# A change to a kernel

A Trainium2 kernel in raw Bass. Each change is traced through the code before it is run; then its result is given, and at the end why.

## The inputs

From the reference program:

~~~python
D_MODEL = 1024
BATCH = 1
SEQ = 256
DEPTH = 2
ROPE_THETA = 10000.0
NORM_EPS = 1e-6
Q_BLOCK = 128
MOBA_HEADS = 8
MOBA_HEAD_DIM = 64
MOBA_BLOCK = 256
MOBA_TOPK = 3
MOBA_Q_CHUNK = 32
DIFF_HEADS = 4
DIFF_HEAD_DIM = 64
DIFF_V_DIM = 2 * DIFF_HEAD_DIM
MOBA_W = MOBA_HEADS * MOBA_HEAD_DIM
DIFF_QK_W = DIFF_HEADS * 2 * DIFF_HEAD_DIM
DIFF_V_W = DIFF_HEADS * DIFF_V_DIM
EVEN_IN = 3 * MOBA_W + 2 * DIFF_QK_W + DIFF_V_W
EVEN_MIX = MOBA_W + DIFF_V_W
EVEN_SPLITS = (MOBA_W, 2 * MOBA_W, 3 * MOBA_W, 3 * MOBA_W + DIFF_QK_W, 3 * MOBA_W + 2 * DIFF_QK_W)
MLA_HEADS = 16
MLA_Q_RANK = 256
MLA_KV_RANK = 128
MLA_NOPE = 64
MLA_ROPE = 32
MLA_V = 64
ODD_IN = MLA_Q_RANK + MLA_KV_RANK + MLA_ROPE
ODD_MIX = MLA_HEADS * MLA_V
N_GROUPS = 4
EXPERTS_PER_GROUP = 8
N_EXPERTS = N_GROUPS * EXPERTS_PER_GROUP
EXPERT_TOPK = 2
EXPERT_FF = 256
N_EVEN = (DEPTH + 1) // 2
N_ODD = DEPTH // 2
kernel_name = "hybrid_moba_diffattn_mla_hiermoe"
_drawn_inputs = setup_inputs
def setup_inputs(seed: int = 0) -> dict:
    key = jax.random.key(seed)
    ks = jax.random.split(key, 32)
    D = D_MODEL
    def nrm(k, shape, scale):
        return jax.random.normal(k, shape, jnp.float32) * scale
    return {
        "x": nrm(ks[0], (BATCH, SEQ, D), 1.0),
        "attn_norm": 1.0 + nrm(ks[1], (DEPTH, D), 0.02),
        "ev_w_in": nrm(ks[2], (N_EVEN, D, EVEN_IN), D ** -0.5),
        "ev_lambda_q1": nrm(ks[3], (N_EVEN, DIFF_HEAD_DIM), 0.1),
        "ev_lambda_k1": nrm(ks[4], (N_EVEN, DIFF_HEAD_DIM), 0.1),
        "ev_lambda_q2": nrm(ks[5], (N_EVEN, DIFF_HEAD_DIM), 0.1),
        "ev_lambda_k2": nrm(ks[6], (N_EVEN, DIFF_HEAD_DIM), 0.1),
        "ev_subln": 1.0 + nrm(ks[7], (N_EVEN, DIFF_V_DIM), 0.02),
        "ev_w_out": nrm(ks[8], (N_EVEN, EVEN_MIX, D), EVEN_MIX ** -0.5),
        "od_w_in": nrm(ks[9], (N_ODD, D, ODD_IN), D ** -0.5),
        "od_q_norm": 1.0 + nrm(ks[10], (N_ODD, MLA_Q_RANK), 0.02),
        "od_kv_norm": 1.0 + nrm(ks[11], (N_ODD, MLA_KV_RANK), 0.02),
        "od_w_q_up": nrm(ks[12], (N_ODD, MLA_Q_RANK, MLA_HEADS * (MLA_NOPE + MLA_ROPE)), MLA_Q_RANK ** -0.5),
        "od_w_kv_up": nrm(ks[13], (N_ODD, MLA_KV_RANK, MLA_HEADS * (MLA_NOPE + MLA_V)), MLA_KV_RANK ** -0.5),
        "od_w_out": nrm(ks[14], (N_ODD, ODD_MIX, D), ODD_MIX ** -0.5),
        "ffn_norm": 1.0 + nrm(ks[15], (DEPTH, D), 0.02),
        "moe_w_group": nrm(ks[16], (DEPTH, D, N_GROUPS), D ** -0.5),
        "moe_b_group": nrm(ks[17], (DEPTH, N_GROUPS), 0.01),
        "moe_w_expert": nrm(ks[18], (DEPTH, D, N_EXPERTS), D ** -0.5),
        "moe_b_expert": nrm(ks[19], (DEPTH, N_EXPERTS), 0.01),
        "moe_w_gate": nrm(ks[20], (DEPTH, N_EXPERTS, D, EXPERT_FF), D ** -0.5),
        "moe_w_up": nrm(ks[21], (DEPTH, N_EXPERTS, D, EXPERT_FF), D ** -0.5),
        "moe_w_down": nrm(ks[22], (DEPTH, N_EXPERTS, EXPERT_FF, D), EXPERT_FF ** -0.5),
        "final_norm": 1.0 + nrm(ks[23], (D,), 0.02),
    }
def setup_inputs(seed=0):
    import zlib
    import numpy as np
    out = dict(_drawn_inputs(seed))
    spreads = {}
    factors = {'ev_lambda_q2': 8.0,
     'od_q_norm': 5.362,
     'od_kv_norm': 2.848,
     'moe_b_group': 3.764,
     'moe_b_expert': 3.341,
     'final_norm': 2.904}
    for name, (base, spread) in spreads.items():
        noise = np.random.default_rng([zlib.crc32(name.encode()), seed]).standard_normal(out[name].shape)
        drawn = base * np.exp(spread * noise) if base else spread * noise
        out[name] = __import__('jax').numpy.asarray(drawn.astype(out[name].dtype))
    for name, factor in factors.items():
        out[name] = (out[name] * factor).astype(out[name].dtype)
    return out
~~~

## The kernel

This version passes the check below. Parts that the changes do not touch are left out, as marked.

~~~python
import math
from contextlib import ExitStack
import concourse.bass as bass
from concourse import mybir
F32 = mybir.dt.float32
I32 = mybir.dt.int32
U32 = mybir.dt.uint32
ALU = mybir.AluOpType
ACT = mybir.ActivationFunctionType
AX = mybir.AxisListType
P = 128
EPS = 1e-6
# ... lines 13 to 16 left out
def trunk(nc, x, attn_norm, ev_w_in, ev_lambda_q1, ev_lambda_k1, ev_lambda_q2, ev_lambda_k2, ev_subln, ev_w_out,
          od_w_in, od_q_norm, od_kv_norm, od_w_q_up, od_w_kv_up, od_w_out, ffn_norm, moe_w_group, moe_b_group,
          moe_w_expert, moe_b_expert, moe_w_gate, moe_w_up, moe_w_down, final_norm, rope_tab, out):
    _, S, D = x.shape
    T = S // P
    C = D // P
    LAYERS = attn_norm.shape[0]
    NG = moe_w_group.shape[2]
    NE = moe_w_expert.shape[2]
# ... lines 26 to 28 left out
    QUARTS = NE // LANES
    HD = ev_lambda_q1.shape[1]
    HALF = HD // 2
# ... lines 32 to 43 left out
    with ctx:
        def sb(name, shape, dt=F32):
            return ctx.enter_context(nc.sbuf_tensor(name, shape, dt))
        def sem(name):
            return ctx.enter_context(nc.semaphore(name))
        ps = [ctx.enter_context(nc.psum_tensor(f"ps{i}", [P, 512], F32)) for i in range(8)]
        UNIT = 2 * 2 * C * FF
# ... lines 51 to 56 left out
        stream_raw = [weights[:, 3, UNIT // 2 * h:UNIT // 2 * (h + 1)] for h in range(2)]
# ... lines 58 to 62 left out
        xs = sb("xs", [P, T, D])
        hT = sb("hT", [P, C, S])
        oT = hT
        vh = sb("vh", [P, T, D])
        hp = vh
        scr = sb("scr", [P, 3072])
# ... lines 69 to 75 stand in the diff
        xgT = scr[:, 0:C * P].rearrange("p (c s) -> p c s", c=C)
        ysb = scr[:, 0:D]
        hid = scr[:, 1024:1280].rearrange("p (c f) -> p c f", c=FC)
        hidT = scr[:, 1280:1536].rearrange("p (c s) -> p c s", c=FC)
# ... lines 80 to 85 left out
        gain = sb("gain", [P, D])
# ... lines 87 to 91 left out
        ident = sb("ident", [P, P])
        tri = sb("tri", [P, P])
        ones = sb("ones", [P, P])
        wr = sb("wr", [P, C, NG + NE])
        br = sb("br", [P, LAYERS, NG + NE])
        gcol = sb("gcol", [P, 2 * LAYERS, C])
# ... lines 98 to 106 left out
        before = sb("before", [1, QUARTS + 1, QUARTS])
        bounds = sb("bounds", [1, LAYERS, QUARTS + 2], I32)
        st = sb("st", [P, 144])
        ss, ms, rstd = st[:, 0:2], st[:, 2:4], st[:, 4:6]
# ... lines 111 to 125 left out
        lg, lge, routed, second = (rt[:, T * NE * k:T * NE * (k + 1)].rearrange("p (t e) -> p t e", t=T)
                                   for k in range(4))
        best = rt[:, 4 * T * NE:6 * T * NE].rearrange("p (t k e) -> p t k e", t=T, k=2)
        lgp = sb("lgp", [P, T, 8])[:, :, :]
# ... lines 130 to 135 left out
        exceeds = scr[0:1, 1024:1024 + 8 * QUARTS].rearrange("p (q m) -> p q m", m=8)
        cnt_ge = scr[0:1, 1408:1408 + (QUARTS + 1) * QUARTS].rearrange("p (k q) -> p k q", q=QUARTS)
        def bc(ap, shape, axis):
# ... lines 139 to 145 stand in the diff
        dn_loaded = [sem("down_loaded_even"), sem("down_loaded_odd")]
        gain_loaded, wr_loaded, wr_ready = sem("gain_loaded"), sem("wr_loaded"), sem("wr_ready")
        early_loaded = sem("early_loaded")
        consts, kzero, ident_made = sem("consts"), sem("kzero"), sem("ident_made")
# ... lines 150 to 152 left out
        xr = [[sem(f"x_ready{n}_{t}") for t in range(T)] for n in N5]
        xT_ready = sem("xT_ready")
        hT_ready = sem("hT_ready")
        ss_ready = sem("ss_ready")
        rec_ready = sem("rec_ready")
        rstd_ready = sem("rstd_ready")
        xT_act = [sem(f"xT_act{l}") for l in range(LAYERS)]
        z_ready, z_roped, v_ready = sem("z_ready"), sem("z_roped"), sem("v_ready")
        zrT_ready, qk_evac = sem("zrT_ready"), sem("qk_evac")
        L2 = range(LAYERS)
# ... lines 163 to 167 left out
        pT_evac = sem("pT_evac")
        pv_done = sem("pv_done")
        oT_evac = sem("oT_evac")
        sso_ready, mso_ready, rso_ready = sem("sso_ready"), sem("mso_ready"), sem("rso_ready")
        on_ready, onT_ready, lam_sum, lam_exp = sem("on_ready"), sem("onT_ready"), sem("lam_sum"), sem("lam_exp")
        wo_ready = sem("wo_ready")
# ... lines 174 to 178 left out
        lg_ready = [sem(f"logits_ready{i}") for i in L2]
# ... lines 180 to 185 left out
        hp_ready = [sem(f"hp_ready{i}") for i in L2]
        bounds_ready = [sem(f"bounds_ready{i}") for i in L2]
        pick_made = [sem(f"pick_made{i}") for i in L2]
        pick_ready = [sem(f"pick_ready{i}") for i in L2]
        xg_ready = [[sem(f"xg_ready{i}_{h}") for h in range(2)] for i in L2]
        xgT_a = [sem(f"xgT_act{i}") for i in L2]
        xgT_d = [sem(f"xgT_dve{i}") for i in L2]
        cT = [sem(f"comb_transposed{i}") for i in L2]
        comb_sb = [sem(f"comb_sb{i}") for i in L2]
        a_done = [sem(f"gate_up_done{i}") for i in L2]
        silu_done = [sem(f"silu_done{i}") for i in L2]
# ... lines 197 to 205 stand in the diff
        v_items = [2 * n + t for n in (2, 5) for t in range(T)]
        proj0 = []
# ... lines 208 to 220 left out
                rest = rest[2:] if r > 2 else rest[1:]
        proj1 += rest
# ... lines 223 to 228 stand in the diff
            if layer == 1 or s < 8:
                return s
# ... lines 231 to 236 stand in the diff
        gate_dram = moe_w_gate.rearrange("l e (p c) f -> l e p (c f)", c=C)
        up_dram = moe_w_up.rearrange("l e (p c) f -> l e p (c f)", c=C)
        down_dram = moe_w_down.rearrange("l e (p c) n -> l e p (c n)", c=FC)
        def jobs_of(eng, l, q):
            _, pair = nc.values_load_multi_w_load_instructions(
                bounds[0:1, l, bass.ds(q, 2)], engines=[eng.engine], min_val=0, max_val=8 * QUARTS)
            return pair
        def load_router(eng, l):
            eng.dma_start(wr[:, :, 0:NG], moe_w_group[l].rearrange("(p c) g -> p c g", c=C)).then_inc(wr_loaded, 16)
            eng.dma_start(wr[:, :, NG:], moe_w_expert[l].rearrange("(p c) g -> p c g", c=C)).then_inc(wr_loaded, 16)
        block = ctx.enter_context(nc.Block())
        @block.sync
        def _(sp):
            def load_stream(slot, dst, src):
                sp.dma_start(dst, src).then_inc(stream_loaded[slot], 16)
            def load_gu(l, q, part, parity, experts=range(2)):
                for e in experts:
                    for k, w in enumerate((gate_dram, up_dram)):
                        sp.dma_start(w_gu[:, GU_AT[parity][part], e, k].rearrange("p c f -> p (c f)"),
                                     w[l, q * LANES + 2 * part + e]).then_inc((gua_loaded, gub_loaded)[part][parity], 16)
# ... lines 257 to 260 left out
            w_in = ev_w_in[0].rearrange("(p c) n -> p c n", c=C)
            w_in_sb = [s.rearrange("p (c n) -> p c n", c=C) for s in stream_raw]
# ... lines 263 to 274 stand in the diff
                    load_gu(0, 0, 0, 0, (1,))
                    sp.dma_start(gain[:, :], ffn_norm[0].partition_broadcast(P)).then_inc(gain_loaded, 16)
# ... lines 277 to 280 left out
            sp.wait_ge(z_ready, 2 * 5)
            load_w_out(0, ev_w_out, 0, 0)
            load_down(0, 0, 0)
            sp.wait_ge(z_ready, 2 * 6)
# ... lines 285 to 287 left out
            def experts(l):
# ... lines 289 to 292 left out
                sp.wait_ge(bounds_ready[l], 1)
                with sp.Fori(0, QUARTS // 2 - 1) as i:
                    for half in range(2):
                        q = 2 * i + 2 + half
                        before_last = jobs_before(l, q - 1)
                        sp.wait_ge(a_done[l], before_last)
                        load_gu(l, q, 0, half)
                        sp.wait_ge(b_done[l], before_last)
                        load_down(l, q - 1, 1 - half)
                        load_gu(l, q, 1, half)
# ... lines 303 to 314 stand in the diff
            sp.wait_ge(b_done[0], jobs_before(0, QUARTS))
            load_down(1, 0, 0)
            sp.wait_ge(qmm_ready, 8)
            load_w_out(1, od_w_out, 0, 1)
            sp.wait_ge(kvmm_ready, len(kv_list))
            load_w_out(1, od_w_out, 1, 0)
            load_router(sp, 1)
            sp.wait_ge(kr_spread, 1)
            sp.dma_start(gain[:, :], ffn_norm[1].partition_broadcast(P)).then_inc(gain_loaded, 16)
            experts(1)
            sp.dma_start(gain[:, :], final_norm.partition_broadcast(P)).then_inc(gain_loaded, 16)
# ... lines 326 to 330 left out
        def _(pool):
# ... lines 332 to 359 left out
                        allow_small_or_imprecise_dtypes=True))
            then(g.memset(thr[:, :, 0:1], -1.0))
# ... lines 362 to 368 stand in the diff
            pool.wait_ge(cT_evac, 1)
            g.tensor_copy(kT1[NOPE:QH, :, :], bc(krT[NOPE:QH, :], [RR, NH1, S], [1])).then_inc(kr_spread, 1)
            pool.wait_ge(kr_spread, 1)
            scale_router(1)
# ... lines 373 to 404 stand in the diff
                    else:
                        pe.wait_ge(z_roped, i + 1)
                        if i >= 2:
                            pe.wait_ge(qk_evac, i - 1)
                        else:
                            pe.wait_ge(hT_ready, 4)
# ... lines 411 to 413 left out
            def attention(l):
                for s in range(NSTEP + 3):
                    if s < NSTEP:
# ... lines 417 to 428 left out
                        else:
                            q, k, K = qT1[:, s, :], kT1[:, s, :], QH
# ... lines 431 to 436 stand in the diff
                        if u >= 2:
                            pe.wait_ge(pT_evac, 12 * l + u - 1)
                        src = prob[(s - 2 - diff(l, s - 2)) % 4]
                        for j in range(3):
                            m = tr(ps[6 + u % 2][:, P * j:P * j + P], src[:, P * j:P * j + P], ident[:, :])
# ... lines 442 to 450 stand in the diff
                            mm(o[:, a:a + P], pT[:, 0:P], v[:, 0, :], start=True, stop=True)
# ... lines 452 to 482 stand in the diff
                    for c in range(C):
                        m = mm(ps[4 + t][:, 0:ODN], hT[:, c, P * t:P * t + P], w[:, c, :],
# ... lines 485 to 497 left out
                for what, i in proj1:
# ... lines 499 to 515 left out
                    if what == "q":
                        if i == 0:
                            pe.wait_ge(stream_loaded[1], 16 * 5)
                        g, t = divmod(i, T)
                        for c in range(2):
                            m = mm(b[:, 0:4 * QH], cqT[:, c, P * t:P * t + P], wq[:, c, 4 * QH * g:4 * QH * g + 4 * QH],
                                   start=(c == 0), stop=(c == 1))
# ... lines 523 to 529 stand in the diff
                    else:
                        for r in range(2):
# ... lines 532 to 549 stand in the diff
                mm(ps[5][:, NE:2 * NE], tri[:, :], routed[:, 1, :], start=False, stop=True)
# ... lines 551 to 556 stand in the diff
                with pe.Fori(0, QUARTS // 2) as i:
                    for half in range(2):
# ... lines 559 to 561 left out
                        with pe.Fori(first, end) as job:
                            pe.wait_ge(pick_ready[l], job + 1)
# ... lines 564 to 584 left out
                            pe.wait_ge(hid_ready[l], job + 1)
# ... lines 586 to 588 left out
                            pe.wait_ge(dn_loaded[half], gen)
                            pe.wait_ge(hidT_sb[l], job + 1)
                            for n in range(2):
                                for c in range(FC):
                                    for e in range(LANES):
                                        m = mm(ps[4 + n][SLOTS * e:SLOTS * e + SLOTS, :],
# ... lines 595 to 601 stand in the diff
                                for t in range(T):
# ... lines 603 to 628 stand in the diff
        def _(act):
            A = nc.scalar.activation
# ... lines 631 to 637 stand in the diff
                    if n in (1, 3):
                        act.wait_ge(xT_ready, 4 * n + 2 * t + 2)
# ... lines 640 to 648 stand in the diff
                        n, t = divmod(i, T)
                        act.wait_ge(z_ready, i + 1)
                        A(vh[:, t, 512 * (n // 5):512 * (n // 5) + 512], ps[4 + i % 4][:, :], ACT.Identity,
                          scale=rstd[:, t:t + 1]).then_inc(v_ready, 1)
                    elif what == "T":
# ... lines 654 to 656 left out
                        src = ps[i % 2][:, :].rearrange("p (b s) -> p b s", b=4)
                        if n % 3 == 0:
                            nc.scalar.copy(qT0[:, b0:b0 + 4, P * t:P * t + P], src).then_inc(qk_evac, 1)
# ... lines 660 to 664 left out
            def attention(l):
                for s in range(NSTEP + 4):
                    if s < NSTEP:
                        act.wait_ge(m_ready, NSTEP * l + s + 1)
                        k = s % 4
                        A(prob[k][:, 0:P], prob[k][:, 0:P], ACT.Exp, bias=nm[:, k, 0:1], scale=SCALE[l],
                          accum_out=sm[:, k, 0:1])
                        A(prob[k][:, P:3 * P], prob[k][:, P:3 * P], ACT.Exp, bias=nm[:, k, 1:2], scale=SCALE[l],
                          accum_out=sm[:, k, 1:2]).then_inc(e_ready, 1)
# ... lines 674 to 682 stand in the diff
                            b = (u - 8) // 2
                            act.wait_ge(pv_done, 12 * l + u + 1)
                            if b:
                                act.wait_ge(sso_ready, b)
                            for j in range(4):
                                m = A(tmp_sin[:, P * j:P * j + P], ps[2 + b][:, P * j:P * j + P], ACT.Square,
                                      accum_out=sso[:, 4 * b + j:4 * b + j + 1])
                            m.then_inc(sso_ready, 1)
                    elif u is not None and u % 2:
# ... lines 692 to 698 stand in the diff
                    act.wait_ge(z1_sb, t + 1)
# ... lines 700 to 704 left out
                A(rs1, ms1, ACT.Sqrt).then_inc(rs1_ready, 1)
                act.wait_ge(cT_ready, 1)
                nc.scalar.copy(krT[NOPE:QH, :], ps[7][NOPE:QH, S:2 * S]).then_inc(cT_evac, 1)
# ... lines 708 to 731 left out
            def experts(l):
                act.wait_ge(bounds_ready[l], 1)
                with act.Fori(0, QUARTS // 2) as i:
                    for half in range(2):
                        q = 2 * i + half
                        first, end = jobs_of(act, l, q)
                        with act.Fori(first, end) as job:
                            act.wait_ge(xg_ready[l][0], job + 1)
                            nc.scalar.copy(xgT[:, 0:4, :].rearrange("p c s -> p (c s)"), ps[4][:, :]
                                           ).then_inc(xgT_a[l], 1)
                            act.wait_ge(a_done[l], job + 1)
                            A(sil, ps[6][:, 0:FF], ACT.Silu).then_inc(silu_done[l], 1)
# ... lines 744 to 759 stand in the diff
            for k, v in enumerate((ev_lambda_q1, ev_lambda_k1, ev_lambda_q2, ev_lambda_k2)):
# ... lines 761 to 764 left out
            for l in L2:
# ... lines 766 to 772 stand in the diff
            attention(0)
            act.wait_ge(mso_ready, 1)
            A(rso, mso, ACT.Sqrt).then_inc(rso_ready, 1)
            for b in range(2):
                act.wait_ge(onT_ready, b + 1)
# ... lines 778 to 796 stand in the diff
            links = [0]
            def link(ins):
                links[0] += 1
                ins.then_inc(chain, 1)
# ... lines 801 to 823 stand in the diff
                V.tensor_tensor(a, src, cos, ALU.mult)
                link(V.tensor_tensor(b, src, sin, ALU.mult))
# ... lines 826 to 832 stand in the diff
                link(i)
                for r, i in enumerate(rope_items):
# ... lines 835 to 840 left out
                    src = ps[4 + i % 4][:, :].rearrange("p (m h) -> p m h", h=HALF)
# ... lines 842 to 889 left out
            def add_residual(l):
                for t in range(T):
                    for n in range(2):
# ... lines 893 to 898 stand in the diff
                link(V.tensor_scalar(ms1[:, :, 1], ss1[:, :, 1], 1.0 / KR, EPS, ALU.mult, ALU.add))
                V.reciprocal(ms1, ms1).then_inc(ms1_ready, 1)
# ... lines 901 to 910 left out
                for i in range(8):
# ... lines 912 to 923 left out
                    sin = bc(rope[:, t, 80:96], [P, 4, 2, RR // 2], [1, 1])
                    rotate(d[:, :, NOPE:].rearrange("p h (k e) -> p h k e", k=2),
# ... lines 926 to 941 stand in the diff
                                               br[:, l, NG:], ALU.mult, ALU.add)
                link(i)
                for t in range(T):
                    i = V.max(top[:, 0, t, :], lgp[:, t, :])
                link(i)
# ... lines 947 to 1038 left out
            V.reciprocal(mso, mso).then_inc(mso_ready, 1)
            dve.wait_ge(rso_ready, 1)
            dve.wait_ge(pT_ready, 12)
            for b in range(2):
                V.tensor_tensor(on[:, 512 * b:512 * b + 512].rearrange("p (i d) -> p i d", i=4),
# ... lines 1044 to 1063 stand in the diff
        "ev_w_out", "od_w_in", "od_q_norm", "od_kv_norm", "od_w_q_up", "od_w_kv_up", "od_w_out", "ffn_norm",
        "moe_w_group", "moe_b_group", "moe_w_expert", "moe_b_expert", "moe_w_gate", "moe_w_up", "moe_w_down",
# ... lines 1066 to 1090 left out
~~~

## The check

Each version is built for the chip and then run in the instruction-level simulator with its race detector on. The run must end, and the outputs must be finite and agree with the reference within bounds. A version can fail by a data race, a semaphore race, a deadlock, NaN or inf, wrong values, a read of memory that it has not written, or a refusal by the build. The simulator fills memory that was never written with NaN and refuses most reads of bytes that still belong to an earlier tile.

## Change 1, to the kernel above

~~~diff
--- before.py
+++ after.py
@@ -69,7 +69,7 @@
         rot = [scr[:, 512 * i:512 * i + 512] for i in range(2)]
         tmp_cos, tmp_sin = scr[:, 1024:1536], scr[:, 1536:2048]
         prob = [scr[:, 384 * i:384 * i + 384] for i in range(4)]
-        probT = [scr[:, 2048 + 384 * i:2432 + 384 * i] for i in range(2)]
+        probT = [scr[:, 2048:2432], scr[:, 2432:2816], scr[:, 1536:1920]]
         junk = [scr[:, D * t:D * t + D] for t in range(T)]
         on = scr[:, 0:D]
         z1 = scr[:, 2048:2048 + T * ODN].rearrange("p (t n) -> p t n", t=T)
@@ -139,7 +139,9 @@
             for a in axis:
                 ap = ap.unsqueeze(a)
             return ap.to_broadcast(shape)
-        x_loaded, smalls_loaded = sem("x_loaded"), sem("smalls_loaded")
+        x_loaded = [sem("x0_loaded"), sem("x1_loaded")]
+        smalls_loaded, w_in_first = sem("smalls_loaded"), [sem("w_in_first0"), sem("w_in_first1")]
+        gcol_loaded = sem("gcol_loaded")
         stream_loaded = [sem("stream_loaded0"), sem("stream_loaded1")]
         gua_loaded = [sem("gate_up_01_loaded_even"), sem("gate_up_01_loaded_odd")]
         gub_loaded = [sem("gate_up_23_loaded_even"), sem("gate_up_23_loaded_odd")]
@@ -197,9 +199,11 @@
         hid_ready = [sem(f"hid_ready{i}") for i in L2]
         hidT_ready = [sem(f"hidT_ready{i}") for i in L2]
         hidT_sb = [sem(f"hidT_sb{i}") for i in L2]
+        b_half = [sem(f"down_half{i}") for i in L2]
         b_done = [sem(f"down_done{i}") for i in L2]
         y_a = [sem(f"y_act{i}") for i in L2]
         y_d = [sem(f"y_dve{i}") for i in L2]
+        comb0_done = [sem(f"comb_done_tile0_{i}") for i in L2]
         comb_done = [sem(f"comb_done{i}") for i in L2]
         y_out, stored = sem("y_out"), sem("stored")
         rope_items = [2 * n + t for n in (0, 1, 3, 4) for t in range(T)]
@@ -223,6 +227,7 @@
         mm1 = [it for it in proj1 if it[0] != "T"]
         kv_list = [it for it in mm1 if it[0] != "q"]
         NSTEP = 16
+        WARM_UP = 12
         def unit(layer, s):
             if not 0 <= s < NSTEP:
                 return None
@@ -231,6 +236,10 @@
             return 8 + (s - 9) // 2 if s % 2 else None
         def diff(layer, s):
             return layer == 0 and s >= 8
+        def buffer_of(layer, u):
+            return (u % 2, u - 1) if layer == 0 and u >= 8 else (u % 3, u - 2)
+        WO_AT, WO_LOADS = [[0, 1], [1, 0]], [[3, 4], [6, 6]]
+        FILL_FROM, FILLS = [12, 7], [7, 12]
         WO_BANK = [[0, 1, 6, 7], [2, 3, 6, 7]]
         x_dram = x[0].rearrange("(t p) d -> p t d", p=P)
         out_dram = out[0].rearrange("(t p) d -> p t d", p=P)
@@ -263,12 +272,17 @@
             def load_w_out(l, w, half, h):
                 v = w[0].rearrange("(c p) n -> p c n", p=P)
                 load_stream(h, stream_raw[h].rearrange("p (c n) -> p c n", c=C // 2), v[:, 4 * half:4 * half + 4, :])
-            for t in range(T):
-                sp.dma_start(xs[:, t, :], x_dram[:, t, :]).then_inc(x_loaded, 16)
+            sp.dma_start(xs[:, 0, :], x_dram[:, 0, :]).then_inc(x_loaded[0], 16)
             for n in range(DH):
                 if n >= 2:
                     sp.wait_ge(z_ready, 2 * (n - 1))
-                load_stream(n % 2, w_in_sb[n % 2], w_in[:, :, 512 * n:512 * n + 512])
+                if n == 0:
+                    for h in range(2):
+                        sp.dma_start(w_in_sb[0][:, 4 * h:4 * h + 4, :], w_in[:, 4 * h:4 * h + 4, 0:512]
+                                     ).then_inc(w_in_first[h], 16)
+                    sp.dma_start(xs[:, 1, :], x_dram[:, 1, :]).then_inc(x_loaded[1], 16)
+                else:
+                    load_stream(n % 2, w_in_sb[n % 2], w_in[:, :, 512 * n:512 * n + 512])
                 if n == 1:
                     load_gu(0, 0, 0, 0, (0,))
                 if n == 2:
@@ -303,12 +317,12 @@
                 sp.wait_ge(b_done[l], jobs_before(l, QUARTS - 1))
                 load_down(l, QUARTS - 1, 1)
             experts(0)
-            load_gu(1, 0, 0, 0)
             sp.wait_ge(a_done[0], jobs_before(0, QUARTS))
             load_stream(0, stream_raw[0][:, 0:C * ODN].rearrange("p (c n) -> p c n", c=C),
                         od_w_in[0].rearrange("(p c) n -> p c n", c=C))
             load_stream(1, stream_raw[1][:, 0:2 * QH * NH1].rearrange("p (c n) -> p c n", c=2),
                         od_w_q_up[0].rearrange("(c p) n -> p c n", p=P))
+            load_gu(1, 0, 0, 0)
             load_gu(1, 0, 1, 0)
             sp.wait_ge(z1_ready, 2)
             load_stream(0, stream_raw[0][:, 0:P * NH1], od_w_kv_up[0])
@@ -362,7 +376,7 @@
             g.nop().then_inc(consts, 1)
             def scale_router(l):
                 pool.wait_ge(wr_loaded, 32 * (l + 1))
-                pool.wait_ge(early_loaded, 16 * 3)
+                pool.wait_ge(early_loaded, 16 * 2)
                 g.tensor_tensor(wr[:, :, :], wr[:, :, :], bc(gcol[:, 2 * l + 1, :], [P, C, NG + NE], [2]), ALU.mult
                                 ).then_inc(wr_ready, 1)
             scale_router(0)
@@ -373,32 +387,33 @@
         @block.tensor
         def _(pe):
             mm, tr = nc.tensor.matmul, nc.tensor.transpose
-            def transpose_x(n):
-                for t in range(T):
-                    if n == 0:
-                        pe.wait_ge(x_loaded, 32)
-                        pe.wait_ge(ident_made, 1)
-                    else:
-                        pe.wait_ge(xr[n][t], 2)
-                    v = xs[:, t, :].rearrange("s (p c) -> s c p", c=C)
-                    for h in range(2):
-                        for j in range(4):
-                            i = tr(ps[2 * t + h][:, P * j:P * j + P], v[:, 4 * h + j, :], ident[:, :])
-                        i.then_inc(xT_ready, 1)
+            def transpose_x(n, t):
+                if n == 0:
+                    pe.wait_ge(x_loaded[t], 16)
+                else:
+                    pe.wait_ge(xr[n][t], 2)
+                v = xs[:, t, :].rearrange("s (p c) -> s c p", c=C)
+                for h in range(2):
+                    for j in range(4):
+                        i = tr(ps[2 * t + h][:, P * j:P * j + P], v[:, 4 * h + j, :], ident[:, :])
+                    i.then_inc(xT_ready, 1)
             def project0():
                 w = [s.rearrange("p (c n) -> p c n", c=C) for s in stream_raw]
                 for what, i in proj0:
                     if what == "z":
                         n, t = divmod(i, T)
-                        if t == 0:
-                            pe.wait_ge(stream_loaded[n % 2], 16 * (n // 2 + 1))
+                        if t == 0 and n >= 1:
+                            pe.wait_ge(stream_loaded[n % 2], 16 * ((n + 1) // 2))
                         if n == 0:
+                            transpose_x(0, t)
                             pe.wait_ge(hT_ready, 2 * t + 2)
                         if i >= 4 and i - 4 in rope_items:
                             pe.wait_ge(z_roped, rope_items.index(i - 4) + 1)
                         elif i >= 4:
                             pe.wait_ge(v_ready, v_items.index(i - 4) + 1)
                         for c in range(C):
+                            if i == 0 and c % 4 == 0:
+                                pe.wait_ge(w_in_first[c // 4], 16)
                             m = mm(ps[4 + i % 4][:, :], hT[:, c, P * t:P * t + P], w[n % 2][:, c, :],
                                    start=(c == 0), stop=(c == C - 1))
                         m.then_inc(z_ready, 1)
@@ -431,6 +446,7 @@
                         mm(ps[4 + s % 2][:, 0:P], q[0:K, 0:P], k[0:K, 0:P], start=True, stop=True)
                         mm(ps[4 + s % 2][:, P:3 * P], q[0:K, P:S], k[0:K, 0:S], start=True, stop=True
                            ).then_inc(s_ready, 1)
+                    out_products_between(l, s)
                     u = unit(l, s - 2)
                     if u is not None:
                         pe.wait_ge(p_ready, 12 * l + u + 1)
@@ -442,9 +458,9 @@
                         m.then_inc(pT_ready, 1)
                     u = unit(l, s - 3)
                     if u is not None:
-                        pe.wait_ge(pT_evac, 12 * l + u + 1)
-                        pT = probT[u % 2]
+                        pT = probT[buffer_of(l, u)[0]]
                         if diff(l, s - 3):
+                            pe.wait_ge(pT_evac, 12 * l + u + 1)
                             h = u - 8
                             o, a = ps[2 + h // 2], 256 * (h % 2)
                             v = vh[:, :, 512 + P * h:512 + P * h + P]
@@ -452,31 +468,74 @@
                             mm(o[:, a + P:a + 2 * P], pT[:, P:2 * P], v[:, 0, :], start=True, stop=False)
                             mm(o[:, a + P:a + 2 * P], pT[:, 2 * P:3 * P], v[:, 1, :], start=False, stop=True
                                ).then_inc(pv_done, 1)
-                        else:
-                            pair, r = divmod(u, 2)
+                        elif u % 2:
+                            pe.wait_ge(pT_evac, 12 * l + u + 1)
+                            pair = u // 2
                             if pair >= 2:
                                 pe.wait_ge(oT_evac, 6 * l + pair - 1)
-                            o = ps[pair % 2][64 * r:64 * r + 64, :]
-                            v = vh[:, :, 64 * u:64 * u + 64]
-                            mm(o[:, 0:S], v[:, 0, :], pT[:, 0:S], start=True, stop=False)
-                            mm(o[:, P:S], v[:, 1, :], pT[:, 2 * P:3 * P], start=False, stop=True
-                               ).then_inc(pv_done, 1)
-            def project_out(l, half, h, loads):
-                w = stream_raw[h].rearrange("p (c n) -> p c n", c=4)
-                pe.wait_ge(stream_loaded[h], 16 * loads)
-                pe.wait_ge(oT_evac, 6 * l + (4 if half == 0 else (6 if l == 0 else 8)))
-                if half == 0:
-                    pe.wait_ge(pT_evac, 12 * l + (12 if l == 0 else 16))
-                for t in range(T):
-                    for n in range(2):
-                        for c in range(4):
-                            m = mm(ps[WO_BANK[l][2 * t + n]][:, :], oT[:, 4 * half + c, P * t:P * t + P],
-                                   w[:, c, 512 * n:512 * n + 512], start=(half == 0 and c == 0),
-                                   stop=(half == 1 and c == 3), skip_group_check=True)
-                        if half == 1:
-                            m.then_inc(wo_ready, 1)
+                            for kt in range(T):
+                                for r in range(2):
+                                    head = 2 * pair + r
+                                    o = ps[pair % 2][64 * r:64 * r + 64, :]
+                                    v = vh[:, kt, 64 * head:64 * head + 64]
+                                    pT = probT[buffer_of(l, head)[0]]
+                                    if kt == 0:
+                                        mm(o[:, 0:S], v, pT[:, 0:S], start=True, stop=False)
+                                    else:
+                                        mm(o[:, P:S], v, pT[:, 2 * P:3 * P], start=False, stop=True
+                                           ).then_inc(pv_done, 1)
+            def out_product(l, t, n, c):
+                w = stream_raw[WO_AT[l][c // 4]].rearrange("p (c n) -> p c n", c=4)
+                return mm(ps[WO_BANK[l][2 * t + n]][:, :], oT[:, c, P * t:P * t + P],
+                          w[:, c % 4, 512 * n:512 * n + 512], start=(c == 0), stop=(c == C - 1),
+                          skip_group_check=True)
+            def out_loaded(l, half):
+                pe.wait_ge(stream_loaded[WO_AT[l][half]], 16 * WO_LOADS[l][half])
+            def out_products_between(l, s):
+                if s - FILL_FROM[l] in range(FILLS[l]):
+                    c, n = divmod(s - FILL_FROM[l], 2)
+                    if n == 0:
+                        if c % 4 == 0:
+                            out_loaded(l, c // 4)
+                        pe.wait_ge(oT_evac, 6 * l + (4 if l == 0 else c + 1))
+                    out_product(l, 0, n, c)
+            def rest_of_half0(l):
+                for i in range(FILLS[l], 8):
+                    out_product(l, 0, i % 2, i // 2)
+                pe.wait_ge(pT_evac, 12 * l + (12 if l == 0 else 16))
+                for n in range(2):
+                    for c in range(4):
+                        out_product(l, 1, n, c)
+            def half1(l):
+                if FILLS[l] < 9:
+                    out_loaded(l, 1)
+                pe.wait_ge(oT_evac, 6 * l + (6 if l == 0 else 8))
+                for n in range(2):
+                    for c in range(4, 8):
+                        if 2 * c + n >= FILLS[l]:
+                            m = out_product(l, 0, n, c)
+                    m.then_inc(wo_ready, 1)
+                for c in range(4, 8):
+                    m = out_product(l, 1, 0, c)
+                m.then_inc(wo_ready, 1)
+                transpose_x(2 * l + 1, 0)
+                for c in (4, 5):
+                    out_product(l, 1, 1, c)
+                router_product(l, 0)
+                for c in (6, 7):
+                    m = out_product(l, 1, 1, c)
+                m.then_inc(wo_ready, 1)
+            def router_product(l, t):
+                if t == 0:
+                    pe.wait_ge(wr_ready, l + 1)
+                pe.wait_ge(hT_ready, 6 * l + 4 + t + 1)
+                pe.wait_ge(xT_act[l], t + 1)
+                for c in range(C):
+                    m = mm(ps[4][:, 64 * t:64 * t + NG + NE], hT[:, c, P * t:P * t + P], wr[:, c, :],
+                           start=(c == 0), stop=(c == C - 1))
+                m.then_inc(lg_ready[l], 1)
             def project1():
-                pe.wait_ge(stream_loaded[0], 16 * 5)
+                pe.wait_ge(stream_loaded[0], 16 * 4)
                 w = stream_raw[0][:, 0:C * ODN].rearrange("p (c n) -> p c n", c=C)
                 for t in range(T):
                     pe.wait_ge(hT_ready, 6 + 2 * t + 2)
@@ -523,7 +582,7 @@
                         m.then_inc(qmm_ready, 1)
                     elif what == "v":
                         if i == 0:
-                            pe.wait_ge(stream_loaded[0], 16 * 6)
+                            pe.wait_ge(stream_loaded[0], 16 * 5)
                         n, t = divmod(i, T)
                         mm(b[:, :], ckvT[:, P * t:P * t + P], wkv[:, 8 * n:8 * n + 8, 1, :], start=True, stop=True
                            ).then_inc(kvmm_ready, 1)
@@ -532,18 +591,13 @@
                             m = mm(b[0:NOPE, S * r:S * r + S], wkv[:, 2 * i + r, 0, :], ckvT, start=True, stop=True)
                         m.then_inc(kvmm_ready, 1)
             def route(l):
-                pe.wait_ge(wr_ready, l + 1)
-                for t in range(T):
-                    pe.wait_ge(hT_ready, 6 * l + 4 + t + 1)
-                    pe.wait_ge(xT_act[l], t + 1)
-                    for c in range(C):
-                        m = mm(ps[4][:, 64 * t:64 * t + NG + NE], hT[:, c, P * t:P * t + P], wr[:, c, :],
-                               start=(c == 0), stop=(c == C - 1))
-                    m.then_inc(lg_ready[l], 1)
-                for t in range(T):
+                transpose_x(2 * l + 1, 1)
+                router_product(l, 1)
+                def residual(t):
                     for n in range(2):
                         mm(ps[2 * t + n][:, :], ident[:, :], xs[:, t, 512 * n:512 * n + 512], start=True, stop=False,
                            skip_group_check=True)
+                residual(0)
                 pe.wait_ge(routed_ready[l], 1)
                 mm(ps[5][:, 0:NE], tri[:, :], routed[:, 0, :], start=True, stop=True)
                 mm(ps[5][:, NE:2 * NE], ones[:, :], routed[:, 0, :], start=True, stop=False)
@@ -551,6 +605,7 @@
                 mm(ps[5][:, 2 * NE:3 * NE], ones[:, :], routed[:, 0, :], start=True, stop=False)
                 mm(ps[5][:, 2 * NE:3 * NE], ones[:, :], routed[:, 1, :], start=False, stop=True
                    ).then_inc(pos_ready[l], 1)
+                residual(1)
             def experts(l):
                 pe.wait_ge(bounds_ready[l], 1)
                 pe.wait_ge(hp_ready[l], 2)
@@ -595,7 +650,7 @@
                                                hidT[:, c, SLOTS * e:SLOTS * e + SLOTS],
                                                w_dn[:, DN_AT, e, c, 512 * n:512 * n + 512], start=(c == 0),
                                                stop=(c == FC - 1))
-                            m.then_inc(b_done[l], 1)
+                                m.then_inc((b_half, b_done)[n][l], 1)
                             pe.wait_ge(comb_sb[l], job + 1)
                             for n in range(2):
                                 pe.wait_ge((y_a, y_d)[n][l], job + 1)
@@ -603,26 +658,28 @@
                                     m = mm(ps[2 * t + n][:, :], comb[:, P * t:P * t + P],
                                            ysb[:, 512 * n:512 * n + 512], start=False, stop=False,
                                            skip_group_check=True)
-                            m.then_inc(comb_done[l], 1)
-            transpose_x(0)
+                                    if n == 1:
+                                        m.then_inc((comb0_done, comb_done)[t][l], 1)
+            pe.wait_ge(ident_made, 1)
+            for i in range(WARM_UP):
+                mm(ps[7][:, 0:P], ident[:, :], ident[:, :], start=True, stop=True)
             project0()
             attention(0)
-            project_out(0, 0, 0, 4)
+            rest_of_half0(0)
             pe.wait_ge(on_ready, 2)
             for b in range(2):
                 for j in range(4):
                     m = tr(ps[4 + b][:, P * j:P * j + P], on[:, 512 * b + P * j:512 * b + P * j + P], ident[:, :])
                 m.then_inc(onT_ready, 1)
-            project_out(0, 1, 1, 4)
-            transpose_x(1)
+            half1(0)
             route(0)
             experts(0)
-            transpose_x(2)
+            transpose_x(2, 0)
+            transpose_x(2, 1)
             project1()
             attention(1)
-            project_out(1, 0, 1, 6)
-            project_out(1, 1, 0, 7)
-            transpose_x(3)
+            rest_of_half0(1)
+            half1(1)
             route(1)
             experts(1)
         @block.scalar
@@ -631,7 +688,7 @@
             def square_sums(n):
                 for t in range(T):
                     if n == 0:
-                        act.wait_ge(x_loaded, 32)
+                        act.wait_ge(x_loaded[t], 16)
                     else:
                         act.wait_ge(xr[n][t], 2)
                     A(junk[t], xs[:, t, :], ACT.Square, accum_out=ss[:, t:t + 1]).then_inc(ss_ready, 1)
@@ -640,9 +697,8 @@
                         nc.scalar.copy(hT[:, 4:8, P * t:P * t + P],
                                        ps[2 * t + 1][:, :].rearrange("p (c s) -> p c s", c=4)
                                        ).then_inc(xT_act[n // 2], 1)
-            def root(n):
-                act.wait_ge(rec_ready, n + 1)
-                A(rstd, ms, ACT.Sqrt).then_inc(rstd_ready, 1)
+                    act.wait_ge(rec_ready, 2 * n + t + 1)
+                    A(rstd[:, t:t + 1], ms[:, t:t + 1], ACT.Sqrt).then_inc(rstd_ready, 1)
             def project0():
                 for what, i in proj0:
                     if what == "z" and i in v_items:
@@ -674,9 +730,10 @@
                     u = unit(l, s - 2)
                     if u is not None:
                         act.wait_ge(pT_ready, 12 * l + u + 1)
-                        if u >= 2:
-                            act.wait_ge(pv_done, 12 * l + u - 1)
-                        nc.scalar.copy(probT[u % 2], ps[6 + u % 2][:, 0:3 * P]).then_inc(pT_evac, 1)
+                        buf, used = buffer_of(l, u)
+                        if used >= 1:
+                            act.wait_ge(pv_done, 12 * l + used)
+                        nc.scalar.copy(probT[buf], ps[6 + u % 2][:, 0:3 * P]).then_inc(pT_evac, 1)
                     u = unit(l, s - 4)
                     if u is not None and diff(l, s - 4):
                         if u % 2:
@@ -692,7 +749,7 @@
                         act.wait_ge(pv_done, 12 * l + u + 1)
                         nc.scalar.copy(oT[:, u // 2, :], ps[u // 2 % 2][:, 0:S]).then_inc(oT_evac, 1)
             def project1():
-                act.wait_ge(rstd_ready, 2 + 1)
+                act.wait_ge(rstd_ready, 2 * 2 + T)
                 for t in range(T):
                     act.wait_ge(z1_ready, t + 1)
                     A(z1[:, t, :], ps[4 + t][:, 0:ODN], ACT.Identity, scale=rstd[:, t:t + 1]).then_inc(z1_sb, 1)
@@ -744,16 +801,16 @@
                             act.wait_ge(hidT_ready[l], job + 1)
                             nc.scalar.copy(hidT[:, :, :].rearrange("p c s -> p (c s)"), ps[7][:, 0:256]
                                            ).then_inc(hidT_sb[l], 1)
-                            act.wait_ge(b_done[l], job + 1)
+                            act.wait_ge(b_half[l], job + 1)
                             nc.scalar.copy(ysb[:, 0:512], ps[4][:, :]).then_inc(y_a[l], 1)
                 jobs = act.value_load(bounds[0:1, l, QUARTS:QUARTS + 1], min_val=1, max_val=8 * QUARTS)
-                act.wait_ge(comb_done[l], jobs)
+                act.wait_ge(comb0_done[l], jobs)
                 for n in range(2):
                     nc.scalar.copy(xs[:, 0, 512 * n:512 * n + 512], ps[n][:, :]).then_inc(xr[2 * l + 2][0], 1)
             def small(dst, src, **kw):
                 act.dma_start(dst, src, **kw).then_inc(smalls_loaded, 16)
-            for dst, src in ((gcol[:, 0::2, :], attn_norm.rearrange("l (p c) -> p l c", c=C)),
-                             (gcol[:, 1::2, :], ffn_norm.rearrange("l (p c) -> p l c", c=C)),
+            act.dma_start(gcol[:, 0::2, :], attn_norm.rearrange("l (p c) -> p l c", c=C)).then_inc(gcol_loaded, 16)
+            for dst, src in ((gcol[:, 1::2, :], ffn_norm.rearrange("l (p c) -> p l c", c=C)),
                              (rope[:, :, :], rope_tab.rearrange("(t p) f -> p t f", p=P))):
                 act.dma_start(dst, src).then_inc(early_loaded, 16)
             load_router(act, 0)
@@ -766,7 +823,6 @@
                 small(br[:, l, 0:NG], moe_b_group[l].partition_broadcast(P))
                 small(br[:, l, NG:], moe_b_expert[l].partition_broadcast(P))
             square_sums(0)
-            root(0)
             act.wait_ge(lam_sum, 1)
             A(lexp, lsum, ACT.Exp).then_inc(lam_exp, 1)
             project0()
@@ -778,19 +834,15 @@
                 A(oT[:, 4 + 2 * b:6 + 2 * b, :].rearrange("p h s -> p (h s)"), ps[4 + b][:, :], ACT.Identity,
                   scale=gsub[:, 0:1]).then_inc(oT_evac, 1)
             square_sums(1)
-            root(1)
             route(0)
             experts(0)
             square_sums(2)
-            root(2)
             project1()
             attention(1)
             square_sums(3)
-            root(3)
             route(1)
             experts(1)
             square_sums(4)
-            root(4)
         @block.vector
         def _(dve):
             V = nc.vector
@@ -801,23 +853,34 @@
                 dve.wait_ge(chain, links[0])
             def norm(n):
                 if n == 0:
-                    dve.wait_ge(early_loaded, 16 * 3)
+                    dve.wait_ge(gcol_loaded, 16)
+                for t in range(T):
+                    norm_tile(n, t)
+            def norm_tile(n, t):
                 if n in (0, 2):
-                    for t in range(T):
-                        for h in range(2):
-                            dve.wait_ge(xT_ready, 4 * n + 2 * t + h + 1)
-                            V.tensor_tensor(hT[:, 4 * h:4 * h + 4, P * t:P * t + P],
-                                            ps[2 * t + h][:, :].rearrange("p (c s) -> p c s", c=4),
-                                            bc(gcol[:, n, 4 * h:4 * h + 4], [P, 4, P], [2]), ALU.mult
-                                            ).then_inc(hT_ready, 1)
+                    for h in range(2):
+                        dve.wait_ge(xT_ready, 4 * n + 2 * t + h + 1)
+                        V.tensor_tensor(hT[:, 4 * h:4 * h + 4, P * t:P * t + P],
+                                        ps[2 * t + h][:, :].rearrange("p (c s) -> p c s", c=4),
+                                        bc(gcol[:, n, 4 * h:4 * h + 4], [P, 4, P], [2]), ALU.mult
+                                        ).then_inc(hT_ready, 1)
                 if n in (1, 3):
-                    for t in range(T):
-                        dve.wait_ge(xT_ready, 4 * n + 2 * t + 1)
-                        V.tensor_copy(hT[:, 0:4, P * t:P * t + P],
-                                      ps[2 * t][:, :].rearrange("p (c s) -> p c s", c=4)).then_inc(hT_ready, 1)
-                dve.wait_ge(ss_ready, 2 * n + 2)
-                link(V.tensor_scalar(ms, ss, 1.0 / D, EPS, ALU.mult, ALU.add))
-                V.reciprocal(ms, ms).then_inc(rec_ready, 1)
+                    dve.wait_ge(xT_ready, 4 * n + 2 * t + 1)
+                    V.tensor_copy(hT[:, 0:4, P * t:P * t + P],
+                                  ps[2 * t][:, :].rearrange("p (c s) -> p c s", c=4)).then_inc(hT_ready, 1)
+                dve.wait_ge(ss_ready, 2 * n + t + 1)
+                link(V.tensor_scalar(ms[:, t:t + 1], ss[:, t:t + 1], 1.0 / D, EPS, ALU.mult, ALU.add))
+                V.reciprocal(ms[:, t:t + 1], ms[:, t:t + 1]).then_inc(rec_ready, 1)
+            def for_router(l, t):
+                n = 2 * l + 1
+                norm_tile(n, t)
+                dve.wait_ge(rstd_ready, 2 * n + t + 1)
+                if t == 0:
+                    dve.wait_ge(gain_loaded, 16 * (l + 1))
+                V.scalar_tensor_tensor(hp[:, t, :].rearrange("s (c p) -> s p c", c=C),
+                                       xs[:, t, :].rearrange("s (p c) -> s p c", c=C), rstd[:, t:t + 1],
+                                       gain[:, :].rearrange("s (p c) -> s p c", c=C), ALU.mult, ALU.mult
+                                       ).then_inc(hp_ready[l], 1)
             def rotate(dst, src, cos, sin, width, h):
                 a = tmp_cos[:, 0:width].rearrange("p (n k h) -> p n k h", k=2, h=h)
                 b = tmp_sin[:, 0:width].rearrange("p (n k h) -> p n k h", k=2, h=h)
@@ -826,7 +889,8 @@
                 V.tensor_tensor(dst[:, :, 0, :], a[:, :, 0, :], b[:, :, 1, :], ALU.subtract)
                 return V.tensor_tensor(dst[:, :, 1, :], a[:, :, 1, :], b[:, :, 0, :], ALU.add)
             def project0():
-                dve.wait_ge(rstd_ready, 0 + 1)
+                dve.wait_ge(rstd_ready, T)
+                dve.wait_ge(early_loaded, 16 * 2)
                 for t in range(T):
                     i = V.tensor_scalar(rope0[:, t, :, :].rearrange("p k h -> p (k h)"), rope[:, t, 0:2 * HALF],
                                         rstd[:, t:t + 1], None, ALU.mult)
@@ -893,6 +957,9 @@
                         dve.wait_ge(wo_ready, 4 * l + 2 * t + n + 1)
                         v = xs[:, t, 512 * n:512 * n + 512]
                         V.tensor_tensor(v, v, ps[WO_BANK[l][2 * t + n]][:, :], ALU.add).then_inc(xr[2 * l + 1][t], 1)
+                        if (t, n) == (1, 0):
+                            for_router(l, 0)
+                for_router(l, 1)
             def project1():
                 dve.wait_ge(ss1_ready, 2)
                 V.tensor_scalar(ms1[:, :, 0], ss1[:, :, 0], 1.0 / QR, EPS, ALU.mult, ALU.add)
@@ -926,16 +993,8 @@
                            b[:, :, NOPE:].rearrange("p h (k e) -> p h k e", k=2), cos, sin, 4 * RR, RR // 2
                            ).then_inc(q_roped, 1)
             def route(l):
-                n = 2 * l + 1
-                dve.wait_ge(rstd_ready, n + 1)
-                dve.wait_ge(gain_loaded, 16 * (l + 1))
-                for t in range(T):
-                    V.scalar_tensor_tensor(hp[:, t, :].rearrange("s (c p) -> s p c", c=C),
-                                           xs[:, t, :].rearrange("s (p c) -> s p c", c=C), rstd[:, t:t + 1],
-                                           gain[:, :].rearrange("s (p c) -> s p c", c=C), ALU.mult, ALU.mult
-                                           ).then_inc(hp_ready[l], 1)
-                dve.wait_ge(lg_ready[l], 2)
-                for t in range(T):
+                for t in range(T):
+                    dve.wait_ge(lg_ready[l], t + 1)
                     V.scalar_tensor_tensor(lgp[:, t, 0:NG], ps[4][:, 64 * t:64 * t + NG], rstd[:, t:t + 1],
                                            br[:, l, 0:NG], ALU.mult, ALU.add)
                     i = V.scalar_tensor_tensor(lg[:, t, :], ps[4][:, 64 * t + NG:64 * t + NG + NE], rstd[:, t:t + 1],
@@ -1044,20 +1103,18 @@
                                 ps[2 + b][:, :].rearrange("p (i d) -> p i d", i=4),
                                 bc(rso[:, 4 * b:4 * b + 4], [P, 4, DV], [2]), ALU.mult).then_inc(on_ready, 1)
             add_residual(0)
-            norm(1)
             route(0)
             experts(0)
             norm(2)
             project1()
             attention(1)
             add_residual(1)
-            norm(3)
             route(1)
             experts(1)
             norm(4)
-            dve.wait_ge(rstd_ready, 4 + 1)
             dve.wait_ge(gain_loaded, 16 * 3)
             for t in range(T):
+                dve.wait_ge(rstd_ready, 2 * 4 + t + 1)
                 V.scalar_tensor_tensor(xs[:, t, :], xs[:, t, :], rstd[:, t:t + 1], gain[:, :], ALU.mult, ALU.mult
                                        ).then_inc(y_out, 1)
 _INS = ["x", "attn_norm", "ev_w_in", "ev_lambda_q1", "ev_lambda_k1", "ev_lambda_q2", "ev_lambda_k2", "ev_subln",
~~~

### Trace

**Step 1. Inventory, in diff order.**
- `probT` gains a third buffer, `scr[:, 1536:1920]`.
- `x_loaded` is split per tile. `w_in_first` and `gcol_loaded` are new.
- `b_half` and `comb0_done` are new.
- `WARM_UP`, `buffer_of`, `WO_AT`, `WO_LOADS`, `FILL_FROM` and `FILLS` are new.
- Sync: x tile 0, then w_in chunk 0 in two halves, then x tile 1. `load_gu(1, 0, 0, 0)` moves later.
- Pool: `early_loaded` threshold goes from 48 to 32.
- PE: transposes per tile, `out_products_between` inside attention, PV by head pairs, `half1`, `router_product`, split residuals, and per-bank or per-tile increments in experts.
- ACT: root is merged into `square_sums` per tile. The probT wait is new. `b_half` and `comb0_done` waits replace `b_done` and `comb_done`.
- DVE: `norm_tile`, and `for_router` inside `add_residual`. `route` waits `lg_ready` per tile.

**Step 2. Load counts.** w_in has 3072/512 = 6 chunks. Stream 0 now counts chunks 2 and 4 (2 loads), then w_out (3), od_w_in (4), kv_up (5) and w_out half 1 (6). Stream 1 counts chunks 1, 3 and 5 (3 loads), then w_out (4), q_up (5) and w_out (6). The waits `16 * ((n + 1) // 2)` give 1,1,2,2,3 for n=1..5. `WO_LOADS` is [3,4] and [6,6], and project1 uses 4, 5 and 5. All agree. The early pair is now the ffn gcol and rope, so 32 is right. DVE waits `gcol_loaded` before the attn gcol, and 32 before rope.

**Step 3. Start of PE.** The warm-up reads `ident` after `ident_made` and writes ps[7]. The next writer of ps[7] is PE itself, with a start. z0 needs hT_ready 2, produced by DVE tile 0 from xT_ready 1 and 2. DVE then waits ss_ready 1, from ACT. `transpose_x(0, 1)` follows z0, and nothing z0 needs comes from tile 1. The exact order of `proj0` is left out; with the z items of n=0 first there is no cycle.

**Step 4. probT reuse.** With three buffers, u overwrites u-3, so head u-3 must be finished: pv_done u-2. `(u % 3, u - 2)` says that. In layer 0, u=8 uses buffer 0, last used by u=6, and needs 7; it waits 7. u=9 uses buffer 1, last used by 7, and waits 8. u=10 waits 9. In layer 1 a pair's PV at s with u=s-3 waits for evacuation of u, which needs pv_done u-2. Step s-2 already gave u-1. No cycle arises. Does buffer 2 clash with `tmp_sin`? Square writes there wait for pv_done of at least 10, after head 5's read. The earlier rotates precede the z_roped or q_roped waits.

**Step 5. PV pairs.** The two heads start at partitions 0 and 64 of one bank, in different quadrants. The Trainium skill's PSUM page has a start clear only the bank × quadrants written, so the interleaving of r inside kt keeps both sums. `oT_evac` of pair-1 covers the bank's earlier pair.

**Step 6. Filled out products.** Layer 0, s=12..18, i=0..6, goes to ps[0] and ps[1] after oT_evac 4, past the last MoBA pair at s=10. i=7 follows in `rest_of_half0`. Layer 1, s=7..18, covers c=0..5 into ps[2] and ps[3]. c needs evacuation at ACT step 2c+5, and PE is at 7+2c. `half1(1)` finishes c=6,7 for tile 0. Each product occurs once.

**Step 7. half1 against DVE and ACT.** wo_ready reaches 4l+3 before `transpose_x(2l+1, 0)`, which waits xr 2. Tile 0's norm overwrites `hT[:, :, 0:P]`, while the remaining products read columns P:2P. hT_ready counts are 5,6 and 11,12, matching `6 * l + 4 + t + 1`. rec_ready and rstd_ready run at 2n+t+1 on both sides. hp overwrites vh only after wo_ready 4l+3, past all PV. No cycle appears.

**Step 8. The router logits in ps[4].** Tile 0's logits go to `ps[4][:, 64 * t:...]` at columns 0:36, with lg_ready 1. Tile 1's go to columns 64:100 of the same bank, issued in `route` after `transpose_x(2l+1, 1)`, hT_ready 6l+6 and xT_act 2. DVE formerly waited for 2 before any read; now `dve.wait_ge(lg_ready[l], t + 1)` at t=0 needs only 1, met by tile 0. Does anything else make DVE wait for tile 1's products? Before this read DVE passes `for_router(l, 1)`: xT_ready 4n+3, ss_ready 2n+2 and rstd_ready 2n+2. xT_ready comes from transposes issued before the products. The other two come from ACT, which waits xT_ready 4n+4 and rec_ready. None follows PE's `router_product(l, 1)`.

PE does not wait for DVE's read either: its conditions are hT_ready and xT_act, both issued before it. So PE writes of ps[4] over all four quadrants and DVE reads of ps[4] are unordered in both layers. The columns are disjoint, but the PSUM page of the Trainium skill says collisions go by bank × quadrant, with different addresses still colliding, and that guarding must be by bank.

**Step 9. How close in time?** PE can start the eight products once hT tile 1 and ACT's copy exist. DVE still has a reciprocal, a wait on ACT's Sqrt and a 1024-wide `scalar_tensor_tensor` first. The products may well be over by then, so an actual overlap is uncertain; the missing order is certain.

**Step 10. End of experts.** The last job's n=1 issues tile 0's product with `comb0_done`, then tile 1's product, which reads `ysb[:, 512:1024]`, i.e. scr 512:1024. ACT now waits `comb0_done`, copies ps[0] and ps[1] and increments xr[2l+2][0] itself. `square_sums(2l+2)` waits only that xr at t=0 and writes `junk[0]`, scr 0:1024. Is there a wait on comb_done for ACT between? The printed lines have none; the removed `act.wait_ge(comb_done[l], jobs)` was the one. PE's last read and ACT's write are unordered, a second race on SBUF. The two ACT copies give some slack in time, but no semaphore.

**Step 11. Other early signals.** `b_half` lets ACT read ps[4] while PE writes ps[5]: different banks. ysb 0:512 overlaps xgT, whose readers precede the down products. hidT at 1280 is not touched. ACT reads of ps[0] and ps[1] beside PE's ps[3] write are in different banks. `residual(1)` follows tile 1's evacuation.

**Step 12. Weighing.** Counts, fills and buffers close. Two places have no order: the ps[4] read of tile 0 against tile 1's product, met first in route(0), and junk[0] over ysb after experts(0). The forecast is a data race, reported first on bank ps[4] if the detector judges banks, otherwise on scr. The doubt is whether the detector judges by order or by actual overlap.

Verdict before the run: it fails with a data race (chance of passing: 21 in 100).

### Result

The version failed with a data race.

~~~text
PsumBankConflict: PSUM bank conflict (core 0): DVE READ(ps4) and the earlier PE WRITE(ps4) both use PSUM bank 4, partitions 0-31, and nothing orders them: the earlier instruction is PE instruction #324 and engine DVE is only synchronized with PE instructions through #316.
Prior Instruction I-962 :  PE Matmult out=[dt.float32@ps4_set+64:[[512, 128], [1, 36]]] in=[dt.float32@wr_set+252:[[288, 128], [1, 36]], dt.float32@hT_set+1920:[[2048, 128], [1, 128]]] start_tensor_calc=False stop_tensor_calc=True tile_size=(128, 128) tile_position=(0, 0)  update:S[logits_ready0]++1
Current Instruction I-2795 : DVE TensorScalarPtr wait:S[logits_ready0]>=1 out=[dt.float32@lgp_set:[[16, 128], [1, 4]]] in=[dt.float32@ps4_set:[[512, 128], [1, 4]], dt.float32@st_set+4:[[144, 128], [1, 1]], dt.float32@br_set:[[72, 128], [1, 4]]] op0=AluOpType.mult reverse0=False op1=AluOpType.add reverse1=False apply_transpose=False is_tensor_scalar_addr=False is_scalar_tensor_tensor=True is_tensor_tensor_scan=False negate_second_output=False 
~~~

## Trying a fix

Step 8 found this fault: DVE's `lgp` read of ps4 waits only `logits_ready0` >= 1, which syncs it with PE through #316, while #324 writes `ps4_set+64`. The first read needs both increments. Step 10's unordered `junk[0]` write needs `comb_done` on ACT.

~~~diff
--- before.py
+++ after.py
@@ -808,4 +808,5 @@
                 for n in range(2):
                     nc.scalar.copy(xs[:, 0, 512 * n:512 * n + 512], ps[n][:, :]).then_inc(xr[2 * l + 2][0], 1)
+                act.wait_ge(comb_done[l], jobs)
             def small(dst, src, **kw):
                 act.dma_start(dst, src, **kw).then_inc(smalls_loaded, 16)
@@ -995,5 +996,5 @@
             def route(l):
                 for t in range(T):
-                    dve.wait_ge(lg_ready[l], t + 1)
+                    dve.wait_ge(lg_ready[l], T)
                     V.scalar_tensor_tensor(lgp[:, t, 0:NG], ps[4][:, 64 * t:64 * t + NG], rstd[:, t:t + 1],
                                            br[:, l, 0:NG], ALU.mult, ALU.add)
~~~

Waiting for `T` puts both tiles' products before DVE's first logits read; PE needs nothing from DVE's `route` to issue them, so no cycle arises. The `comb_done` wait after the two copies keeps `comb0_done`'s early copy and places the last `ysb` read before `junk[0]` is written. It counts `jobs`, one increment per job. The run stopped in layer 0's routing, so a fault in the bank use of layer 1's fills, which rests partly on left-out lines, could still appear. Chance of passing: 83 in 100.

The patched version passed the check.

The pass confirms that both orders suffice on the simulator; the patched version was not run on a chip. The `junk[0]` wait was not tested alone. "which syncs it with PE through #316" is false: that increment comes from tile 0's earlier products, and #316, tile 1's last transpose, is reached through ACT's `rstd_ready`. The patch cures the fault but gives up reading tile 0's logits early; a separate bank would keep that.

## Why change 1 failed

The Trainium skill's PSUM page sets the rule: two engines are kept apart by bank and 32-partition quadrant, so disjoint columns do not separate them. Before the change, `dve.wait_ge(lg_ready[l], 2)` put both tiles' products before any read. On a chip an actual overlap raises `PSUM_COLLISION` and mostly gives the reader wrong data; whether the two overlap in time was not run.

The trace in hindsight. The forecast was right, and step 8 decided it. The result settles step 12's doubt about the detector: it judges missing order on a bank, even with disjoint columns. Step 9's doubt, whether the accesses meet in time, stays open. Step 10's second fault, `junk[0]` over `ysb[:, 512:1024]` once only `comb0_done` is awaited, was never reported: the first run stopped earlier, and the patched version waits for `comb_done` before that write. Step 3 rested on the left-out order of `proj0`.

To carry over. When a wait for all tiles is split into one wait per tile, check that no tile still being written by PE shares a PSUM bank and quadrant with the tile being read, disjoint columns or not.
